# A change to a kernel

A Trainium2 kernel in Tile. Each change is traced through the code before it is run; then its result is given, and at the end why.

## The inputs

From the reference program:

~~~python
D_MODEL = 1024
BATCH = 1
SEQ = 512
DEPTH = 1
ROPE_THETA = 10000.0
NORM_EPS = 1e-6
GN_EPS = 1e-5
RET_HEADS = 4
RET_DK = 64
RET_DV = 128
RET_CHUNK = 128
NSA_HEADS = 8
NSA_KV_HEADS = 2
NSA_DK = 64
NSA_GROUP = NSA_HEADS // NSA_KV_HEADS
CMP_BLOCK = 32
CMP_STRIDE = 16
CMP_HID = 256
SLC_BLOCK = 64
SLC_TOPK = 16
SLC_LOCAL = 2
WINDOW = 512
NSA_QBLOCK = 128
SEL_BIG = 1e9
NEG = -1e30
D_RET = RET_HEADS * RET_DV
D_NSA = NSA_HEADS * NSA_DK
D_MIX = D_RET + D_NSA
RET_QK = RET_HEADS * RET_DK
NSA_KV = NSA_KV_HEADS * NSA_DK
NSA_GATES = 3 * NSA_HEADS
SPLITS = [RET_QK, RET_QK, D_RET, D_RET, D_NSA] + [NSA_KV] * 6 + [NSA_GATES]
IN_COLS = sum(SPLITS)
D_FF = 2816
CONV_WIDTH = 3
kernel_name = 'hybrid_retention_nsa_convffn_sandwich'
_drawn_inputs = setup_inputs
def setup_inputs(seed: int = 0) -> dict:
    key = jax.random.key(seed)
    ks = jax.random.split(key, 20)
    L = DEPTH
    def nrm(k, shape, scale):
        return jax.random.normal(k, shape, jnp.float32) * scale
    def gain(k, shape):
        return 1.0 + 0.02 * jax.random.normal(k, shape, jnp.float32)
    return {
        'x': nrm(ks[0], (BATCH, SEQ, D_MODEL), 1.0),
        'norm_mix_pre': gain(ks[1], (L, D_MODEL)),
        'w_in': nrm(ks[2], (L, D_MODEL, IN_COLS), D_MODEL ** -0.5),
        'ret_gn_w': gain(ks[3], (L, D_RET)),
        'cmp_k_pos': nrm(ks[4], (L, CMP_BLOCK, NSA_DK), 0.02),
        'cmp_k_w1': nrm(ks[5], (L, CMP_BLOCK * NSA_DK, CMP_HID), (CMP_BLOCK * NSA_DK) ** -0.5),
        'cmp_k_w2': nrm(ks[6], (L, CMP_HID, NSA_DK), CMP_HID ** -0.5),
        'cmp_v_pos': nrm(ks[7], (L, CMP_BLOCK, NSA_DK), 0.02),
        'cmp_v_w1': nrm(ks[8], (L, CMP_BLOCK * NSA_DK, CMP_HID), (CMP_BLOCK * NSA_DK) ** -0.5),
        'cmp_v_w2': nrm(ks[9], (L, CMP_HID, NSA_DK), CMP_HID ** -0.5),
        'w_out': nrm(ks[10], (L, D_MIX, D_MODEL), D_MIX ** -0.5),
        'norm_mix_post': gain(ks[11], (L, D_MODEL)),
        'norm_ffn_pre': gain(ks[12], (L, D_MODEL)),
        'ffn_w_up': nrm(ks[13], (L, D_MODEL, 2 * D_FF), D_MODEL ** -0.5),
        'ffn_conv': nrm(ks[14], (L, CONV_WIDTH, 2 * D_FF), CONV_WIDTH ** -0.5),
        'ffn_w_down': nrm(ks[15], (L, D_FF, D_MODEL), D_FF ** -0.5),
        'norm_ffn_post': gain(ks[16], (L, D_MODEL)),
    }
def setup_inputs(seed=0):
    import zlib
    import numpy as np
    out = dict(_drawn_inputs(seed))
    spreads = {}
    factors = {'ret_gn_w': 3.929,
     'cmp_k_pos': 64.0,
     'cmp_v_pos': 6.579,
     'norm_mix_post': 3.439,
     'norm_ffn_pre': 3.483,
     'norm_ffn_post': 17.482}
    for name, (base, spread) in spreads.items():
        noise = np.random.default_rng([zlib.crc32(name.encode()), seed]).standard_normal(out[name].shape)
        drawn = base * np.exp(spread * noise) if base else spread * noise
        out[name] = __import__('jax').numpy.asarray(drawn.astype(out[name].dtype))
    for name, factor in factors.items():
        out[name] = (out[name] * factor).astype(out[name].dtype)
    return out
~~~

## The kernel

This version passes the check below.

~~~python
from contextlib import ExitStack
import numpy as np
import concourse.bacc as bacc
import concourse.bass as bass
import concourse.tile as tile
from concourse import mybir
F32 = mybir.dt.float32
F32R = mybir.dt.float32r
AF = mybir.ActivationFunctionType
ALU = mybir.AluOpType
AX = mybir.AxisListType
P = 128
D = 1024
S = 512
NT = 4
KT = 8
DFF = 2816
NF = DFF // P
NCMP = 31
NEG = -1e30
RH = 4
GELU_C = 0.7978845608028654
ORDER = (0, 1, 2, 3)
FILL = (14, 15, 16)
SCALE = "AD"
def _rope_tables(pos, dim):
    inv = 1.0 / (10000.0 ** (np.arange(0, dim, 2, dtype=np.float32) / np.float32(dim)))
    ang = pos.astype(np.float32)[:, None] * inv.astype(np.float32)[None, :]
    c, s = np.cos(ang).astype(np.float32), np.sin(ang).astype(np.float32)
    return np.concatenate([c, c], 1), np.concatenate([-s, s], 1)
class _Pack:
    def __init__(self):
        self.parts, self.off, self.n = [], {}, 0
    def add(self, name, a):
        a = np.ascontiguousarray(a, dtype=np.float32).reshape(P, -1)
        self.off[name] = (self.n, a.shape[1])
        self.parts.append(a)
        self.n += a.shape[1]
    def array(self):
        return np.ascontiguousarray(np.concatenate(self.parts, 1))
def _constants():
    pk = _Pack()
    pk.add("ident", np.eye(P))
    c, s = _rope_tables(np.arange(S), 64)
    pk.add("C", c.reshape(NT, P, 64).transpose(1, 0, 2))
    pk.add("S", s.reshape(NT, P, 64).transpose(1, 0, 2))
    i = np.arange(P)
    tri = np.zeros((P, S))
    tri[:, S - P:] = np.where(i[None, :] <= i[:, None], 0.0, NEG)
    pk.add("mask", tri)
    pk.add("rmask", np.where(i[:, None] <= i[None, :], 1.0, 0.0))
    end = np.arange(32) * 16 + 31
    tok = np.arange(S).reshape(NT, P).T
    ok = end[None, None, :] <= tok[:, :, None]
    pk.add("cadd", np.where(ok, 0.0, NEG))
    pk.add("cmul", np.where(ok, 1.0, 0.0))
    gam = 1.0 - 2.0 ** (-5.0 - np.arange(RH, dtype=np.float64))
    pk.add("ks", gam[None, :] ** (-(i[:, None] + 1.0)) / 8.0)
    xi = gam[None, :] ** (i[:, None] + 1.0)
    pk.add("xi", xi)
    pk.add("xi2", xi * xi)
    pk.add("gC", np.stack([np.repeat(gam[2 * p:2 * p + 2] ** 128.0, 64) for p in range(2)], 1))
    cc, cs = _rope_tables(np.tile(end, 4), 64)
    pk.add("Cc", cc)
    pk.add("Sc", cs)
    return pk
def _layout(inp):
    f = lambda n: np.asarray(inp[n])
    x = f("x")[0]
    d = {"x": np.ascontiguousarray(x)}
    d["xT"] = np.ascontiguousarray(x.T.reshape(4, 2, P, S).transpose(0, 2, 1, 3))
    w = f("w_in")[0]
    o = np.cumsum([0, 256, 256, 512, 512, 512, 128, 128, 128, 128, 128, 128, 24])
    rq, rk, rv, rg, nq, kcm, vcm, ksl, vsl, kwn, vwn, ng = [w[:, o[i]:o[i + 1]] for i in range(12)]
    def kpack(m, n):
        k, c = m.shape
        return np.ascontiguousarray(m.reshape(k // (P * n), n, P, c).transpose(0, 2, 1, 3))
    for name, cols in (("w_rg", [rg]), ("w_k", [ksl, kwn, kcm, vcm]), ("w_v", [vsl, vwn, ng]),
                       ("w_nq", [nq]), ("w_rqk", [rq, rk]), ("w_rv", [rv])):
        d[name] = kpack(np.concatenate(cols, 1), 2)
    for kv in "kv":
        m = f(f"cmp_{kv}_w1")[0].reshape(2, 16, 64, 256).transpose(0, 2, 1, 3).reshape(P, 16, 256)
        d[f"w1{kv}"] = np.ascontiguousarray(m.reshape(P, 4, 4, 256).transpose(1, 0, 2, 3))
    wo = f("w_out")[0]
    ret = wo[:512]
    nsa = wo[512:].reshape(2, 2, 2, 64, D).transpose(0, 2, 1, 3, 4).reshape(512, D)
    wo = np.concatenate([ret, nsa], 0)
    d["wo0"] = kpack(wo[:, :512], 2)
    d["wo1"] = kpack(wo[:, 512:], 2)
    up = f("ffn_w_up")[0].reshape(KT, P, 2, NF, P)
    d["wup"] = np.ascontiguousarray(up.transpose(3, 2, 1, 0, 4))
    d["wdn"] = np.ascontiguousarray(f("ffn_w_down")[0].reshape(NF, P, 1, D))
    d["bcast"] = np.stack([f("norm_mix_post")[0], f("norm_ffn_pre")[0], f("norm_ffn_post")[0]], 0)
    d["gnw"] = np.ascontiguousarray(f("ret_gn_w"))
    d["nw"] = np.ascontiguousarray(f("norm_mix_pre")[0].reshape(KT, P).T)
    sm = _Pack()
    pos = np.stack([f(f"cmp_{kv}_pos")[0].reshape(2, 16, 64).transpose(0, 2, 1).reshape(P, 16) for kv in "kv"], 1)
    sm.add("pos", pos)
    sm.add("cw", f("ffn_conv")[0].reshape(3, 2 * NF, P).transpose(2, 1, 0))
    for kv in "kv":
        sm.add(f"w2{kv}", f(f"cmp_{kv}_w2")[0].reshape(2, P, 64).transpose(1, 0, 2))
    d["small"] = sm.array()
    cn = _constants()
    d["consts"] = cn.array()
    return d, sm.off, cn.off
PE, ACT, DVE, POOL, SP = "tensor", "scalar", "vector", "gpsimd", "sync"
WAIT = {PE: (0, 197, 197, 197, 100), ACT: (275, 34, 142, 195, 100), DVE: (210, 150, 127, 160, 100),
        POOL: (205, 61, 60, 95, 100), SP: (160, 160, 160, 160, 0)}
WAIT = {a: dict(zip((PE, ACT, DVE, POOL, SP), w)) for a, w in WAIT.items()}
OUTS = ("out", "accum_out", "ap")
class _Op:
    __slots__ = ("idx", "alts", "rank", "deps", "nwait", "users", "news", "tiles", "start", "end", "eng", "ready", "gelu")
class _Plan:
    def __init__(self, nc):
        self.nc, self.ops, self.slots, self.hist, self.order_of = nc, [], {}, {}, {}
        self.rank = 0
    def engine(self, *names):
        plan = self
        class proxy:
            def __getattr__(self, method):
                return lambda *a, **k: plan.record(names, method, a, k)
        return proxy()
    def tile(self, pool, shape, dt, name, tag, bufs):
        t = pool.tile(shape, dt, name=name, tag=tag, bufs=bufs)
        self.slots[t.tensor.name] = (tag, bufs)
        return t
    @staticmethod
    def region(ap):
        row = ap.ap[0][0]
        p0, f0 = divmod(ap.offset, row) if row else (0, ap.offset)
        parts = ((1 << ap.ap[0][1]) - 1) << p0
        if bass.MemoryType.PSUM in str(ap.space):
            return 1, 1
        offs = np.array([f0])
        for st, n in ap.ap[1:]:
            if st:
                offs = (offs[:, None] + st * np.arange(n)[None, :]).reshape(-1)
        bits = np.zeros(int(offs.max()) + 1, np.uint8)
        bits[offs] = 1
        return parts, int.from_bytes(np.packbits(bits, bitorder="little").tobytes(), "little")
    def record(self, names, method, a, k):
        return self.add({n: (method, a, k) for n in names})
    def add(self, alts):
        op = _Op()
        method, a, k = next(iter(alts.values()))
        op.idx, op.rank = len(self.ops), (self.rank, len(self.ops))
        op.alts = {n: (*x, self.cost(n, *x)) for n, x in alts.items()}
        op.gelu = next((x for x in list(a) + list(k.values()) if x in (AF.Gelu_apprx_tanh, AF.Exp, AF.Tanh)), None)
        op.deps, op.users, op.news, op.tiles = {}, [], [], set()
        acc = [(x, i == 0 or n in OUTS) for i, (n, x) in enumerate([(str(i), x) for i, x in enumerate(a)] + list(k.items()))
               if isinstance(x, bass.AP)]
        for ap, w in acc:
            name = ap.tensor.name
            if name not in self.slots:
                continue
            op.tiles.add(name)
            if name not in self.hist:
                self.hist[name] = []
                op.news.append(name)
                self.order_of[name] = len(self.order_of)
            pm, fm = self.region(ap)
            keep = []
            for e in self.hist[name]:
                j, w2, pm2, fm2 = e
                hit = pm & pm2 and fm & fm2
                if hit and (w or w2) and j != op.idx:
                    op.deps[j] = op.deps.get(j, False) or (w2 and not w)
                if not (w and hit and not (pm2 & ~pm) and not (fm2 & ~fm)):
                    keep.append(e)
            keep.append((op.idx, w, pm, fm))
            self.hist[name] = keep
        self.ops.append(op)
        return op
    @staticmethod
    def cost(eng, method, a, k):
        size = lambda ap: int(np.prod([n for _, n in ap.ap[1:]]))
        aps = [x for x in list(a) + list(k.values()) if isinstance(x, bass.AP)]
        n = max(size(x) for x in aps[:2]) if len(aps) > 1 else size(aps[0])
        psum = any(bass.MemoryType.PSUM in str(x.space) for x in aps)
        ptr = [x for x in aps[1:] if size(x) == 1]
        if method == "dma_start":
            return 475.0
        if method == "memset":
            return 60 + n / 2.0
        if eng == PE:
            if method == "transpose":
                return 110.0
            m, n = size(a[1]), size(a[2])
            if a[1].dtype == F32:
                return max(4 * n / 2.4, 2 * m / 1.2) + 4
            return max(n / 2.4 + 3, m / 1.2)
        if eng == ACT:
            return (52 if psum else 93) + 0.834 * n + 93 * len(ptr)
        if eng == DVE:
            if method == "reciprocal":
                return 60 + 8.4 * n
            if method in ("tensor_scalar", "tensor_copy") and not psum:
                return 62 + n / 1.92 + 65 * len(ptr)
            return 69 + n / 0.96 + (60 * len(ptr) if method == "scalar_tensor_tensor" else 0)
        if k.get("op") == ALU.pow:
            return 400 + 140.0 * n
        return 70 + (2.25 if method == "tensor_tensor" else 3.5) * n
    def schedule(self):
        ops = self.ops
        users = {}
        for op in ops:
            for t in op.tiles:
                users[t] = users.get(t, 0) + 1
        queue, free = {}, {}
        for op in ops:
            op.nwait = len(op.deps)
            op.ready = 560.0
            for j in op.deps:
                ops[j].users.append(op)
            for t in op.news:
                tag, bufs = self.slots[t]
                queue.setdefault(tag, []).append(t)
                free.setdefault(tag, [(0.0, SP)] * bufs)
        live = set()
        head = {tag: 0 for tag in queue}
        tend = {}
        clock = {PE: 0.0, ACT: 0.0, DVE: 0.0, POOL: 0.0, SP: 0.0}
        avail = {e: [] for e in clock}
        table, dma = None, 0.0
        order = []
        def release(op):
            for e in op.alts:
                avail[e].append(op)
        for op in ops:
            if not op.nwait:
                release(op)
        def slot(op, e):
            at = 0.0
            seen = {}
            for t in sorted(op.tiles - live, key=self.order_of.get):
                tag = self.slots[t][0]
                i = seen.get(tag, 0)
                q = queue[tag]
                if head[tag] + i >= len(q) or q[head[tag] + i] != t or i >= len(free[tag]):
                    return None
                f, by = free[tag][i]
                at = max(at, f + WAIT[by][e] if f else 0.0)
                seen[tag] = i + 1
            return at
        while len(order) < len(ops):
            best = None
            for e, now in clock.items():
                pick = None
                for op in avail[e]:
                    at = op.ready
                    if not op.tiles <= live:
                        s = slot(op, e)
                        if s is None:
                            continue
                        at = max(at, s)
                    at = max(at, now)
                    key = (at if at > now else now, op.rank)
                    if pick is None or key < pick[0]:
                        pick = (key, op, at)
                if pick and (best is None or pick[2] < best[2]):
                    best = (e, pick[1], pick[2])
            if best is None:
                raise RuntimeError("no operation can go next")
            e, op, at = best
            method, a, k, cost = op.alts[e]
            if e == ACT and op.gelu is not None:
                kind = op.gelu == AF.Gelu_apprx_tanh
                if table is not None and table != kind:
                    cost += 1283
                table = kind
            op.eng, op.start, op.end = e, at, at + cost
            clock[e] = op.end
            if method == "dma_start":
                nbytes = a[0].size() * 4 if callable(a[0].size) else a[0].size * 4
                dma = max(dma, op.end) + nbytes / 350.0
                op.end = dma + 2000
            for x in op.alts:
                avail[x].remove(op)
            for t in op.tiles - live:
                tag = self.slots[t][0]
                free[tag].pop(0)
                head[tag] += 1
            live |= op.tiles
            for t in op.tiles:
                users[t] -= 1
                tend[t] = max(tend.get(t, (0.0, SP)), (op.end, e))
                if not users[t]:
                    tag = self.slots[t][0]
                    free[tag].append(tend[t])
                    free[tag].sort()
            for u in op.users:
                for x in u.alts:
                    u.ready = max(u.ready, op.end + WAIT[e][x])
                u.nwait -= 1
                if not u.nwait:
                    release(u)
            order.append(op)
        self.order = order
        return order
    def emit(self, tc):
        _Plan.last = self
        with tc.manual_schedule():
            for op in self.schedule():
                method, a, k, _ = op.alts[op.eng]
                i = getattr(getattr(self.nc, op.eng), method)(*a, **k)
                op.ready = i.ins.name
def _body(ctx, tc, io, out, soff, coff):
    nc = tc.nc
    cp = ctx.enter_context(tc.tile_pool(name="cp", bufs=1))
    st = ctx.enter_context(tc.tile_pool(name="st", bufs=4))
    gp = ctx.enter_context(tc.tile_pool(name="gp", bufs=1))
    pp = ctx.enter_context(tc.tile_pool(name="pp", bufs=1, space=bass.MemoryType.PSUM))
    plan = _Plan(nc)
    pe, act, dve, pool, sync = (plan.engine(e) for e in (PE, ACT, DVE, POOL, SP))
    dve_pool = plan.engine(DVE, POOL)
    cnt = [0]
    def nm(s):
        cnt[0] += 1
        return f"{s}_{cnt[0]}"
    def s4(shape, dt=F32, n="s"):
        return plan.tile(gp, shape, dt, nm(n), "s4", 18)
    def k8(shape, dt=F32, n="k"):
        return plan.tile(gp, shape, dt, nm(n), "k8", 5)
    def s2(shape, dt=F32, n="t"):
        return plan.tile(gp, shape, dt, nm(n), "s2", 6)
    def f2(shape, dt=F32, n="t"):
        return plan.tile(gp, shape, dt, nm(n), "f2", 6)
    def pt(shape, dt=F32, n="P"):
        return plan.tile(gp, shape, dt, nm(n), "P", 8)
    def small(shape, dt=F32, n="ce"):
        return plan.tile(gp, shape, dt, nm(n), "ce", 4)
    def tiny(shape, n="y"):
        return plan.tile(gp, shape, F32, nm(n), "tiny", 16)
    def keep(shape, dt=F32, n="c"):
        n = nm(n)
        return plan.tile(cp, shape, dt, n, n, 1)
    def acc(n="acc"):
        return plan.tile(pp, [P, 512], F32, nm(n), "acc", 4)
    def mps(n="m"):
        return plan.tile(pp, [P, 512], F32, nm(n), "m", 3)
    def pvps(n="pv"):
        return plan.tile(pp, [P, 512], F32, nm(n), "pv", 1)
    def copy(o, i, scale=None, engs="A"):
        k = {} if scale is None else {"scale": scale}
        alts = {}
        if "A" in engs:
            alts[ACT] = ("activation", (o, i, AF.Copy), k)
        for c, e in (("D", DVE), ("P", POOL)):
            if c in engs and scale is None:
                alts[e] = ("tensor_copy", (o, i), {})
            elif c in engs:
                alts[e] = ("tensor_scalar", (o, i, scale, None), {"op0": ALU.mult})
        plan.add(alts)
    def f(ap):
        return ap.bitcast(F32)
    taken = [0]
    def nextw(src, a, b, eng=dve, wide=False):
        raw = plan.tile(st, [P, a, b], F32, nm("raw"), "raw", 2)
        first = taken[0] == 0
        parts = [slice(q, q + 1) for q in range(a)] if first else [slice(0, a)]
        taken[0] += 1
        for q in parts:
            (act if first and q.start == 0 else sync).dma_start(raw[:, q], src[:, q])
        if wide:
            both = k8([P, 2, a, b], F32R, "wb")
            wh, wl = both[:, 0], both[:, 1]
        else:
            wh = plan.tile(st, [P, a, b], F32R, nm("wh"), "wh", 3)
            wl = plan.tile(st, [P, a, b], F32R, nm("wl"), "wl", 3)
        for q in parts:
            copy(wh[:, q], raw[:, q], engs="AD" if first else "A")
            eng.tensor_tensor(wl[:, q], raw[:, q], f(wh[:, q]), op=ALU.subtract)
        return wh, wl
    sm = keep([P, io["small"].shape[1]], F32, "sm")
    xh, xl = [], []
    nw = keep([P, KT], F32, "nw")
    mhalf = keep([P, 8], F32, "mhalf")
    pool.memset(mhalf, -0.5)
    act.activation(tiny([P, 8], "warm"), mhalf, AF.Exp)
    warm = keep([P, 512], mybir.dt.bfloat16, "warm")
    dve.memset(warm, 0.0)
    wps = pvps("warm")
    for _ in range(10):
        pe.matmul(wps, warm[:, 0:P], warm, start=True, stop=True)
    cn = keep([P, io["consts"].shape[1]], F32, "cn")
    def load_x(j):
        raw = s4([P, 2, S], n="xraw")
        for a in range(2):
            sync.dma_start(raw[:, a, :], io["xT"][j, :, a, :])
            if j == 0 and a == 0:
                sync.dma_start(nw, io["nw"])
        h, l = s4([P, 2, S], F32R, "xh"), s4([P, 2, S], F32R, "xl")
        for a in range(2):
            sc = nw[:, 2 * j + a:2 * j + a + 1]
            copy(h[:, a, :], raw[:, a, :], scale=sc)
            dve.scalar_tensor_tensor(l[:, a, :], raw[:, a, :], sc, f(h[:, a, :]), op0=ALU.mult, op1=ALU.subtract)
        xh.append(h)
        xl.append(l)
    def C(name):
        o, n = coff[name]
        return cn[:, o:o + n]
    def M(name):
        o, n = soff[name]
        return sm[:, o:o + n]
    ident = C("ident")
    ropeC = C("C").rearrange("p (t d) -> p t d", t=NT)
    ropeS = C("S").rearrange("p (t d) -> p t d", t=NT)
    gnw = keep([P, 512], F32, "gnw")
    def rsqrt(o, var, n):
        pool.tensor_tensor(o, var, mhalf[:, :n], op=ALU.pow)
    ss = keep([P, 4], F32, "ss")
    rstd = keep([P, 4], F32, "rstd")
    nrstd = keep([P, 4], F32, "nrstd")
    hrstd = keep([P, 4], F32, "hrstd")
    ksr = keep([P, 4, RH], F32, "ksr")
    def input_squares():
        for t in range(NT):
            raw = s4([P, D], n="xnat")
            sync.dma_start(raw, io["x"][t * P:(t + 1) * P, :])
            act.activation(raw, raw, AF.Square, accum_out=ss[:, t:t + 1])
    def input_norm():
        sync.dma_start(cn, io["consts"])
        sync.dma_start(sm, io["small"])
        sync.dma_start(gnw, io["gnw"].to_broadcast([P, 512]))
        dve.tensor_scalar(ss, ss, 1.0 / D, 1e-6, op0=ALU.mult, op1=ALU.add)
        rsqrt(rstd, ss, 4)
        dve.tensor_scalar(nrstd, rstd, -1.0, None, op0=ALU.mult)
        dve.tensor_scalar(hrstd, rstd, 0.5, None, op0=ALU.mult)
        dve.tensor_tensor(ksr, rstd.unsqueeze(2).to_broadcast([P, 4, RH]),
                          C("ks").unsqueeze(1).to_broadcast([P, 4, RH]), op=ALU.mult)
    def mm3(o, ah, al, bh, bl, start, stop):
        pe.matmul(o, ah, bh, start=start, stop=False)
        pe.matmul(o, ah, bl, start=False, stop=False)
        pe.matmul(o, al, bh, start=False, stop=stop)
    class Chunk:
        def __init__(self, src, lh, ll, ncols, evac):
            self.src, self.lh, self.ll, self.n, self.evac = src, lh, ll, ncols, evac
            self.acc = [acc() for _ in range(NT)]
        def part(self, js, each=None, wide=False):
            W = {j: nextw(self.src[j], 2, self.n, wide=wide) for j in js}
            if 3 in js:
                order = [(j, a, t) for t in range(NT) for j in js for a in range(2)]
            else:
                order = [(j, a, t) for j in js for a in range(2) for t in range(NT)]
            for j, a, t in order:
                wh, wl = W[j]
                ts = slice(t * P, (t + 1) * P)
                mm3(self.acc[t][:, :self.n], self.lh[j][:, a, ts], self.ll[j][:, a, ts], wh[:, a, :], wl[:, a, :],
                    j == 0 and a == 0, j == 3 and a == 1)
                if j == 3 and a == 1:
                    self.evac(t, self.acc[t])
        def run(self):
            for j in range(4):
                self.part([j])
    def rope(o, xr, nh, t, outdup=False, split=None, eng=dve):
        temp = f2
        ct = ropeC[:, t, :].unsqueeze(1)
        st_ = ropeS[:, t, :].unsqueeze(1)
        a = f2([P, nh, 64], n="ra")
        b = f2([P, nh, 64], n="rb")
        eng.tensor_tensor(a, xr, ct.to_broadcast([P, nh, 64]), op=ALU.mult)
        eng.tensor_tensor(b[:, :, 0:32], xr[:, :, 32:64], st_[:, :, 0:32].to_broadcast([P, nh, 32]), op=ALU.mult)
        eng.tensor_tensor(b[:, :, 32:64], xr[:, :, 0:32], st_[:, :, 32:64].to_broadcast([P, nh, 32]), op=ALU.mult)
        if outdup:
            eng.tensor_tensor(o, a.unsqueeze(2).to_broadcast([P, nh, 2, 64]),
                              b.unsqueeze(2).to_broadcast([P, nh, 2, 64]), op=ALU.add)
        elif split:
            for i, o in enumerate(split):
                eng.tensor_tensor(o.rearrange("p (h d) -> p h d", h=4), a[:, 4 * i:4 * i + 4, :],
                                  b[:, 4 * i:4 * i + 4, :], op=ALU.add)
        else:
            eng.tensor_tensor(o, a, b, op=ALU.add)
    def transpose4(bank, src):
        m = bank("tp").rearrange("p (a b) -> p a b", a=4)
        for q in range(4):
            pe.transpose(m[:, q, :], src(q), ident)
        return m
    G = []
    def ev_rg(t, a):
        g = G[0][:, t, :]
        th = f2([P, 512], n="th")
        act.activation(th, a, AF.Tanh, scale=hrstd[:, t:t + 1])
        copy(g, a, scale=hrstd[:, t:t + 1])
        dve.scalar_tensor_tensor(g, th, 1.0, g, op0=ALU.add, op1=ALU.mult)
        dve_pool.tensor_tensor(g, g, gnw, op=ALU.mult)
    KH, KL = k8([P, 4, S], F32R, "KH"), k8([P, 4, S], F32R, "KL")
    TC = [k8([P, 16, 2, 2, 32], F32R, "Tc") for _ in range(2)]
    for kv in range(2):
        pool.memset(f(TC[kv][64:128, :, :, :, 31:32]), 0.0)
    pos = M("pos").rearrange("p (a j) -> p a j", a=2)
    kbuf, qbuf = [None] * NT, [None] * NT
    def ev_k(t, a):
        xr = pt([P, 4, 64], n="xr")
        copy(xr, a[:, 0:256].rearrange("p (h d) -> p h d", h=4), scale=rstd[:, t:t + 1])
        kcd = pt([P, 4, 2, 64], n="kcd")
        copy(kcd, a[:, 256:512].rearrange("p (h d) -> p h d", h=4).unsqueeze(2).to_broadcast([P, 4, 2, 64]),
             scale=rstd[:, t:t + 1])
        kbuf[t] = xr, kcd
    def post_k(t):
        ts = slice(t * P, (t + 1) * P)
        xr, kcd = kbuf[t]
        kd = f2([P, 4, 2, 64], n="kd")
        rope(kd, xr, 4, t, outdup=True)
        m = transpose4(mps, lambda q: kd[:, q, :, :].rearrange("p a d -> p (a d)"))
        copy(KH[:, :, ts], m)
        dve.tensor_tensor(KL[:, :, ts], m, f(KH[:, :, ts]), op=ALU.subtract)
        m = transpose4(mps, lambda q: kcd[:, q, :, :].rearrange("p a d -> p (a d)"))
        U = f2([P, 4, 8, 16], n="U")
        mv = m.rearrange("p (kv g) (n j) -> p kv (g n) j", kv=2, j=16)
        Uv = U.rearrange("p (kv g) n j -> p kv (g n) j", kv=2)
        for kv in range(2):
            dve.tensor_tensor(Uv[:, kv], mv[:, kv], pos[:, kv, :].unsqueeze(1).to_broadcast([P, 16, 16]), op=ALU.add)
        for kv in range(2):
            for half in range(2):
                n0, u0 = 8 * t - half, 0
                if n0 < 0:
                    n0, u0 = 0, 1
                n1 = 8 * t + 8 - half
                r = slice(64 * half, 64 * half + 64)
                src = U[r, 2 * kv:2 * kv + 2, u0:8, :]
                hi = TC[kv][r, :, 0, :, n0:n1].rearrange("p j g n -> p g n j")
                lo = TC[kv][r, :, 1, :, n0:n1].rearrange("p j g n -> p g n j")
                copy(hi, src)
                dve.tensor_tensor(lo, src, f(hi), op=ALU.subtract)
    VV = [s4([P, 2, 4, 2, 64], F32R, "VV") for _ in range(2)]
    igates = keep([P, NT, 3, 8], F32, "igates")
    def ev_v(t, a):
        av = a[:, 0:256].rearrange("p (h d) -> p h d", h=4)
        v = VV[t // 2][:, t % 2]
        copy(v[:, :, 0, :], av, scale=rstd[:, t:t + 1])
        dve.scalar_tensor_tensor(v[:, :, 1, :], av, rstd[:, t:t + 1], f(v[:, :, 0, :]), op0=ALU.mult, op1=ALU.subtract)
        g = igates[:, t].rearrange("p a b -> p (a b)")
        act.activation(g, a[:, 256:280], AF.Exp, scale=nrstd[:, t:t + 1])
        dve.tensor_scalar(g, g, 1.0, None, op0=ALU.add)
    TQ = [s4([P, 4, 2, P], F32R, "TQ") for _ in range(NT)]
    def ev_nq(t, a):
        xr = pt([P, 8, 64], n="xr")
        copy(xr, a.rearrange("p (h d) -> p h d", h=8), scale=rstd[:, t:t + 1])
        qbuf[t] = xr
    def post_nq(t):
        qn = f2([P, 8, 64], n="qn")
        rope(qn, qbuf[t], 8, t)
        m = transpose4(mps, lambda q: qn[:, 2 * q:2 * q + 2, :].rearrange("p a d -> p (a d)"))
        for e in range(2):
            r = slice(64 * e, 64 * e + 64)
            z = slice(64 - 64 * e, 128 - 64 * e)
            copy(TQ[t][r, :, e, :], m[r])
            dve.tensor_tensor(TQ[t][z, :, e, :], m[r], f(TQ[t][r, :, e, :]), op=ALU.subtract)
    KC = keep([P, 2, 64], F32R, "KC")
    VC = keep([P, 2, 4, 2, 64], F32R, "VC")
    pool.memset(f(VC), 0.0)
    cbank = []
    def compress_mm(kv, j4):
        if len(cbank) <= kv:
            cbank.append((mps if kv else pvps)("cacc"))
        a = cbank[kv][:, 0:256]
        wh, wl = nextw(io["w1v" if kv else "w1k"][j4], 4, 256, eng=dve_pool)
        for jj in range(4):
            j = 4 * j4 + jj
            lhs = TC[kv][:, j].rearrange("p a g n -> p (a g n)")
            pe.matmul(a, lhs, wh[:, jj, :], start=j == 0, stop=False)
            pe.matmul(a, lhs, wl[:, jj, :], start=False, stop=j == 15)
    def compress():
        tmp = f2([64, 512], n="ctmp")
        hid = f2([64, 512], n="hid")
        u = f2([64, 512], n="cu")
        for kv in range(2):
            c = slice(256 * kv, 256 * kv + 256)
            copy(tmp[:, c], cbank[kv][64:128, 0:256])
            dve.tensor_tensor(hid[:, c], cbank[kv][0:64, 0:256], tmp[:, c], op=ALU.add)
        dve.tensor_tensor(u, hid, hid, op=ALU.mult)
        dve.tensor_scalar(u, u, 0.044715, 1.0, op0=ALU.mult, op1=ALU.add)
        dve.tensor_tensor(u, u, hid, op=ALU.mult)
        act.activation(u, u, AF.Tanh, scale=GELU_C)
        dve.scalar_tensor_tensor(hid, u, 1.0, hid, op0=ALU.add, op1=ALU.mult)
        m = mps("hT")
        for q in range(4):
            pe.transpose(m[:, q * 64:q * 64 + 64], hid[:, q * P:(q + 1) * P], ident[:64, :64])
        hk = f2([P, 2, 64], n="hidT")
        dve.tensor_scalar(hk.rearrange("p a n -> p (a n)"), m[:, 0:128], 0.5, None, op0=ALU.mult)
        hv = f2([P, 2, 2, 4, 32], n="hidT")
        for hc in range(2):
            src = m[:, 128 + hc * 64:192 + hc * 64].rearrange("p (g n) -> p g n", g=2)
            dve.tensor_scalar(hv[:, hc], src.unsqueeze(2).to_broadcast([P, 2, 4, 32]), 0.5, None, op0=ALU.mult)
        w2k, w2v = (M(n).rearrange("p (a d) -> p a d", a=2) for n in ("w2k", "w2v"))
        o = mps("kvc")
        for hc in range(2):
            pe.matmul(o[0:64, 0:64], hk[:, hc, :], w2k[:, hc, :], start=hc == 0, stop=hc == 1)
        for g in range(2):
            for hc in range(2):
                pe.matmul(o[:, 64 + g * 64:128 + g * 64], hv[:, hc, g].rearrange("p a n -> p (a n)"), w2v[:, hc, :],
                          start=hc == 0, stop=hc == 1)
        ra, rb = small([64, 64], n="ra"), small([64, 64], n="rb")
        cc, cs = C("Cc"), C("Sc")
        dve.tensor_tensor(ra, o[0:64, 0:64], cc[0:64], op=ALU.mult)
        dve.tensor_tensor(rb[:, 0:32], o[0:64, 32:64], cs[0:64, 0:32], op=ALU.mult)
        dve.tensor_tensor(rb[:, 32:64], o[0:64, 0:32], cs[0:64, 32:64], op=ALU.mult)
        kd = small([64, 2, 64], n="kcdup")
        dve.tensor_tensor(kd, ra.unsqueeze(1).to_broadcast([64, 2, 64]),
                          rb.unsqueeze(1).to_broadcast([64, 2, 64]), op=ALU.add)
        ov = o[:, 64:192].rearrange("p (g d) -> p g d", g=2)
        for h in range(4):
            r = slice(32 * h, 32 * h + 32)
            copy(VC[r, :, h, 0, :], ov[r])
            dve.tensor_tensor(VC[r, :, h, 1, :], ov[r], f(VC[r, :, h, 0, :]), op=ALU.subtract)
        m2 = mps("kcT")
        pe.transpose(m2[:, 0:64], kd.rearrange("p a d -> p (a d)"), ident[:64, :64])
        copy(KC[:, 0, :], m2[:, 0:64])
        dve.tensor_tensor(KC[:, 1, :], m2[:, 0:64], f(KC[:, 0, :]), op=ALU.subtract)
    y32 = [s4([P, 2, S], n="y32") for _ in range(2)]
    cadd = C("cadd").rearrange("p (t n) -> p t n", t=NT)
    cmul = C("cmul").rearrange("p (t n) -> p t n", t=NT)
    mask = C("mask")
    class Unit:
        def __init__(self, g, qb):
            self.g, self.qb, self.N = g, qb, P * (qb + 1)
            self.qts = [TQ[qb][:, 2 * g + h // 2, h % 2, :] for h in range(4)]
            self.sums, self.rr, self.nmx = tiny([P, 12], "sums"), tiny([P, 12], "rr"), tiny([P, 8], "nmx")
            self.gt = igates[:, qb, :, 4 * g:4 * g + 4]
            self.Ps, self.pv = [None, None], None
        def gate(self, b):
            s = slice(4 * b, 4 * b + 4)
            r = self.rr[:, s]
            dve.scalar_tensor_tensor(r, self.sums[:, s], 1e-30, self.gt[:, b, :], op0=ALU.max, op1=ALU.mult)
            dve.reciprocal(r, r)
        def soft(self, b):
            N, Ps = self.N, []
            self.Ps[b] = Ps
            n = 512 // N if N <= 256 else 1
            def score(h0):
                m = mps("s")[:, :n * N].rearrange("p (h k) -> p h k", h=n)
                pg = pt([P, n, N], n="P")
                for i in range(n):
                    pe.matmul(m[:, i, :], self.qts[h0 + i], KH[:, 2 * b + self.g, :N], start=True, stop=False)
                    pe.matmul(m[:, i, :], self.qts[h0 + i], KL[:, 2 * b + self.g, :N], start=False, stop=True)
                for i in range(n):
                    c = 4 * b + h0 + i
                    dve.tensor_tensor_reduce(pg[:, i, :], m[:, i, :], mask[:, S - N:], scale=-0.125, scalar=3e38,
                                             op0=ALU.add, op1=ALU.min, accum_out=self.nmx[:, c:c + 1])
                    act.activation(pg[:, i, :], pg[:, i, :], AF.Exp, bias=self.nmx[:, c:c + 1], scale=-1.0,
                                   accum_out=self.sums[:, 4 + c:5 + c])
                    Ps.append(pg[:, i, :])
                if h0 + n == 4:
                    self.gate(b + 1)
                    for i in range(4):
                        sc = self.rr[:, 4 * (b + 1) + i:4 * (b + 1) + i + 1]
                        copy(Ps[i], Ps[i], scale=sc, engs=SCALE)
            for h in range(0, 4, n):
                score(h)
        def out(self, b):
            if self.pv is None:
                self.pv = pvps()
            Ps, parts = self.Ps[b], {}
            def trans(kb):
                m = transpose4(mps, lambda h: Ps[h][:, kb * P:(kb + 1) * P])
                ph, pl = s2([P, 4, P], F32R, "ph"), s2([P, 4, P], F32R, "pl")
                copy(ph, m)
                dve.tensor_tensor(pl, m, f(ph), op=ALU.subtract)
                parts[kb] = ph, pl
            def pvmm(kb):
                ph, pl = parts[kb]
                v = VV[kb // 2][:, kb % 2, 2 * b + self.g].rearrange("p a d -> p (a d)")
                last = b == 1 and kb == self.qb
                pe.matmul(self.pv, v, ph.rearrange("p a b -> p (a b)"), start=b == 0 and kb == 0, stop=False)
                pe.matmul(self.pv, v, pl.rearrange("p a b -> p (a b)"), start=False, stop=last)
            for kb in range(self.qb + 1):
                trans(kb)
                if kb > 0:
                    pvmm(kb - 1)
            pvmm(self.qb)
        def csoft(self):
            g, qb = self.g, self.qb
            m = mps("cs").rearrange("p (h n) -> p h n", n=32)
            for h in range(4):
                pe.matmul(m[:, h, :], self.qts[h], KC[:, 0, 32 * g:32 * g + 32], start=True, stop=False)
                pe.matmul(m[:, h, :], self.qts[h], KC[:, 1, 32 * g:32 * g + 32], start=False, stop=True)
            e = small([P, 4, 32])
            mx = tiny([P, 4], "cmx")
            dve.tensor_tensor(e, m[:, 0:4, :], cadd[:, qb, :].unsqueeze(1).to_broadcast([P, 4, 32]), op=ALU.add)
            dve.tensor_reduce(mx, e, axis=AX.X, op=ALU.max)
            dve.tensor_tensor(e, e, mx.unsqueeze(2).to_broadcast([P, 4, 32]), op=ALU.subtract)
            act.activation(e, e, AF.Exp, scale=0.125)
            dve.tensor_tensor(e, e, cmul[:, qb, :].unsqueeze(1).to_broadcast([P, 4, 32]), op=ALU.mult)
            dve.tensor_reduce(self.sums[:, 0:4], e, axis=AX.X, op=ALU.add)
            self.gate(0)
            dve.tensor_tensor(e, e, self.rr[:, 0:4].unsqueeze(2).to_broadcast([P, 4, 32]), op=ALU.mult)
            self.e = e
        def cout(self):
            m = mps("ct")
            pe.transpose(m[:, 0:P], self.e.rearrange("p h n -> p (h n)"), ident)
            ch, cl = small([P, P], F32R, "ch"), small([P, P], F32R, "cl")
            copy(ch, m[:, 0:P])
            dve.tensor_tensor(cl, m[:, 0:P], f(ch), op=ALU.subtract)
            for h in range(4):
                vc = VC[:, self.g, h].rearrange("p a d -> p (a d)")
                for c in (ch, cl):
                    pe.matmul(self.pv[:, h * P:(h + 1) * P], vc, c, start=False, stop=False)
        def finish(self):
            g, ts = self.g, slice(self.qb * P, self.qb * P + P)
            lo = s2([64, 512], n="pvl")
            copy(lo, self.pv[64:128, :])
            for q in range(2):
                dve.tensor_tensor(y32[g][64 * q:64 * q + 64, :, ts],
                                  self.pv[0:64, 256 * q:256 * q + 256].rearrange("p (a b) -> p a b", a=2),
                                  lo[:, 256 * q:256 * q + 256].rearrange("p (a b) -> p a b", a=2), op=ALU.add)
    RN, RQ, RK, RV, rets, yns, rdefer = [], [], [], [], [], [], []
    def ret_alloc():
        RQ.append(s4([P, NT, 2, P], n="RQ"))
        RK.append(k8([P, NT, 2, 2, P], n="RK"))
        pool.memset(RK[0][0:64, :, :, 1, :], 0.0)
        pool.memset(RK[0][64:128, :, :, 0, :], 0.0)
        RV.append(k8([P, NT, 512], n="RV"))
        RN.append(s4([P, NT, 256], n="RN"))
        G.append(k8([P, NT, 512], n="G"))
    def ev_rqk(t, a):
        xr = f2([P, 8, 64], n="xr")
        copy(xr[:, 0:4, :], a[:, 0:256].rearrange("p (h d) -> p h d", h=4), scale=rstd[:, t:t + 1])
        dve.tensor_tensor(xr[:, 4:8, :], a[:, 256:512].rearrange("p (h d) -> p h d", h=4),
                          ksr[:, t, :].unsqueeze(2).to_broadcast([P, 4, 64]), op=ALU.mult)
        kn, qn = RN[0][:, t, :], f2([P, 256], n="rqn")
        rope(xr, xr, 8, t, split=(qn, kn), eng=dve_pool)
        def later():
            m = transpose4(acc, lambda q: (qn, kn)[q // 2][:, (q % 2) * P:(q % 2 + 1) * P])
            copy(RQ[0][:, t], m[:, 0:2, :])
            for q in range(2):
                r = slice(64 * q, 64 * q + 64)
                copy(RK[0][r, t, :, q, :], m[r, 2:4, :])
        rdefer.append(later)
    def ev_rv(t, a):
        copy(RV[0][:, t, :], a, scale=rstd[:, t:t + 1])
    yh, yl = [], []
    def y_alloc():
        for _ in range(4):
            yh.append(s4([P, 2, S], F32R, "yh"))
            yl.append(s4([P, 2, S], F32R, "yl"))
    ST = keep([P, 2, 2, P], F32, "ST")
    pool.memset(ST, 0.0)
    gC = C("gC")
    def ret_a(t):
        rq, rk, rv = RQ[0][:, t], RK[0][:, t], RV[0][:, t, :]
        m = acc("rs").rearrange("p (h i) -> p h i", h=4)
        for h in range(4):
            pe.matmul(m[:, h, :], rk[:, h // 2, h % 2, :], rq[:, h // 2, :], start=True, stop=True)
        sT = f2([P, 4, P], n="sT")
        dve.tensor_tensor(sT, m, C("rmask").unsqueeze(1).to_broadcast([P, 4, P]), op=ALU.mult)
        o = acc("ro").rearrange("p (h e) -> p h e", h=4)
        for h in range(4):
            pe.matmul(o[:, h, :], sT[:, h, :], rv[:, h * P:(h + 1) * P], start=True, stop=t == 0)
            if t > 0:
                pe.matmul(o[:, h, :], rq[:, h // 2, :], ST[:, h // 2, h % 2, :], start=False, stop=True)
        if t < 3:
            kvp = acc("kv").rearrange("p (a b e) -> p a b e", a=2, b=2)
            for p in range(2):
                pe.matmul(kvp[:, p].rearrange("p b e -> p (b e)"), RN[0][:, t, p * P:(p + 1) * P],
                          rv[:, 256 * p:256 * p + 256], start=True, stop=True)
            for q in range(2):
                r = slice(64 * q, 64 * q + 64)
                if t > 0:
                    dve.tensor_tensor(ST[r, :, q, :], kvp[r, :, q, :], ST[r, :, q, :], op=ALU.add)
                else:
                    dve.tensor_copy(ST[r, :, q, :], kvp[r, :, q, :])
            for p in range(2):
                dve.tensor_scalar(ST[:, p], ST[:, p], gC[:, p:p + 1], None, op0=ALU.mult)
        bs, mv = tiny([P, 4, 6], "bs"), tiny([P, 4, 2], "mv")
        for h in range(4):
            dve.bn_stats(bs[:, h, :], o[:, h, :])
            dve.bn_aggr(mv[:, h, :], bs[:, h, :])
        rs = tiny([P, 4], "rs")
        dve.tensor_tensor(rs, mv[:, :, 1], C("xi2"), op=ALU.mult)
        dve.tensor_scalar(rs, rs, 1e-5, None, op0=ALU.add)
        rsqrt(rs, rs, 4)
        pool.tensor_tensor(rs, rs, C("xi"), op=ALU.mult)
        gv = G[0][:, t, :].rearrange("p (h e) -> p h e", h=4)
        dve_pool.tensor_tensor(gv, gv, rs.unsqueeze(2).to_broadcast([P, 4, P]), op=ALU.mult)
        rets.append((o, mv, gv))
    def ret_n(t):
        o, mv, gv = rets[t]
        yn = f2([P, 4, P], n="yn")
        yns.append(yn)
        for h in range(4):
            dve.scalar_tensor_tensor(yn[:, h, :], o[:, h, :], mv[:, h, 0:1], gv[:, h, :], op0=ALU.subtract,
                                     op1=ALU.mult)
    def ret_b(t):
        ts = slice(t * P, (t + 1) * P)
        m = transpose4(acc, lambda q: yns[t][:, q, :])
        for p in range(2):
            copy(yh[p][:, :, ts], m[:, 2 * p:2 * p + 2, :])
            dve.tensor_tensor(yl[p][:, :, ts], m[:, 2 * p:2 * p + 2, :], f(yh[p][:, :, ts]), op=ALU.subtract)
    def y_nsa(g, qb):
        ts = slice(qb * P, qb * P + P)
        copy(yh[2 + g][:, :, ts], y32[g][:, :, ts])
        dve.tensor_tensor(yl[2 + g][:, :, ts], y32[g][:, :, ts], f(yh[2 + g][:, :, ts]), op=ALU.subtract)
    mix = []
    sm2 = keep([P, NT, 2], F32, "sm2")
    junk = keep([P, 512], mybir.dt.bfloat16, "junk")
    def ev_wo0(t, a):
        mix.append(s4([P, D], n="mix"))
        dve.tensor_tensor(mix[t][:, 0:512], a, wpost[:, 0:512], op=ALU.mult)
        act.activation(junk, a, AF.Square, accum_out=sm2[:, t, 0:1])
    ck = Chunk(io["w_k"], xh, xl, 512, ev_k)
    for j in range(4):
        if j == 3:
            input_squares()
        load_x(j)
        if j == 3:
            input_norm()
        ck.part([j])
    cq = Chunk(io["w_nq"], xh, xl, 512, ev_nq)
    for t in range(NT):
        cq.part([t])
        post_k(t)
    cv = Chunk(io["w_v"], xh, xl, 280, ev_v)
    for t in range(NT):
        cv.part([t])
        post_nq(t)
    ret_alloc()
    cr = Chunk(io["w_rqk"], xh, xl, 512, ev_rqk)
    for t in range(NT):
        cr.part([t])
        compress_mm(0, t)
        compress_mm(1, t)
    compress()
    units = [Unit(g, qb) for qb in ORDER for g in range(2)]
    steps = [(u, b) for u in units for b in range(2)]
    for i, ((u, b), (w, c)) in enumerate(zip(steps + [(None, 0)], [(None, 0)] + steps)):
        plan.rank = 10 + i / 2
        if u:
            u.soft(b)
            if b == 1:
                u.csoft()
        if w:
            w.out(c)
            if c == 0:
                w.cout()
            else:
                w.finish()
    plan.rank = FILL[0]
    Chunk(io["w_rv"], xh, xl, 512, ev_rv).run()
    plan.rank = FILL[1]
    for op in rdefer:
        op()
    Chunk(io["w_rg"], xh, xl, 512, ev_rg).run()
    plan.rank = FILL[2]
    y_alloc()
    for t in range(NT + 1):
        if t < NT:
            ret_a(t)
        if t > 0:
            ret_n(t - 1)
            ret_b(t - 1)
    plan.rank = 20
    wpost = s4([P, D], n="wpost")
    sync.dma_start(wpost, io["bcast"][0:1, :].to_broadcast([P, D]))
    c0 = Chunk(io["wo0"], yh, yl, 512, ev_wo0)
    c0.part([0])
    c0.part([1])
    plan.rank = 18
    for u in units:
        y_nsa(u.g, u.qb)
    plan.rank = 30
    c0.part([2, 3])
    wpre = s4([P, D], n="wpre")
    sync.dma_start(wpre, io["bcast"][1:2, :].to_broadcast([P, D]))
    w1p = [nextw(io["wo1"][j], 2, 512, wide=j == 3) for j in range(4)]
    h2h = [k8([P, 4, S], F32R, "h2h") for _ in range(2)]
    h2l = [k8([P, 4, S], F32R, "h2l") for _ in range(2)]
    x2 = []
    hns = [None] * NT
    def wo1(t):
        ts = slice(t * P, (t + 1) * P)
        a = acc("wo1")
        for j in range(4):
            for b in range(2):
                mm3(a, yh[j][:, b, ts], yl[j][:, b, ts], w1p[j][0][:, b, :], w1p[j][1][:, b, :],
                    j == 0 and b == 0, j == 3 and b == 1)
        act.activation(junk, a, AF.Square, accum_out=sm2[:, t, 1:2])
        r = tiny([P, 6], "r1")
        dve.tensor_tensor(r[:, 0:1], sm2[:, t, 0:1], sm2[:, t, 1:2], op=ALU.add)
        dve.tensor_scalar(r[:, 0:1], r[:, 0:1], 1.0 / D, 1e-6, op0=ALU.mult, op1=ALU.add)
        rsqrt(r[:, 1:2], r[:, 0:1], 1)
        xr = s4([P, D], n="xres")
        sync.dma_start(xr, io["x"][ts, :])
        x2.append(mix[t])
        dve.tensor_tensor(mix[t][:, 512:1024], a, wpost[:, 512:1024], op=ALU.mult)
        for c in range(2):
            cs = slice(512 * c, 512 * c + 512)
            dve.scalar_tensor_tensor(mix[t][:, cs], mix[t][:, cs], r[:, 1:2], xr[:, cs], op0=ALU.mult, op1=ALU.add)
            act.activation(xr[:, cs], mix[t][:, cs], AF.Square, accum_out=r[:, 4 + c:5 + c])
        dve.tensor_tensor(r[:, 2:3], r[:, 4:5], r[:, 5:6], op=ALU.add)
        dve.tensor_scalar(r[:, 2:3], r[:, 2:3], 1.0 / D, 1e-6, op0=ALU.mult, op1=ALU.add)
        rsqrt(r[:, 3:4], r[:, 2:3], 1)
        for c in range(2):
            cs = slice(512 * c, 512 * c + 512)
            dve.scalar_tensor_tensor(xr[:, cs], mix[t][:, cs], r[:, 3:4], wpre[:, cs], op0=ALU.mult, op1=ALU.mult)
        hns[t] = xr
    def h2(t):
        ts = slice(t * P, (t + 1) * P)
        for q in range(2):
            m = transpose4(mps, lambda k: hns[t][:, (4 * q + k) * P:(4 * q + k + 1) * P])
            copy(h2h[q][:, :, ts], m)
            dve.tensor_tensor(h2l[q][:, :, ts], m, f(h2h[q][:, :, ts]), op=ALU.subtract)
    cw = M("cw").rearrange("p (c w) -> p c w", w=3)
    acts = [s4([P, 2, S], n="act") for _ in range(NF // 2)]
    def up(a, w, c0, c1):
        wh, wl = w
        for k in range(KT):
            bh, bl = h2h[k // 4][:, k % 4, c0:c1], h2l[k // 4][:, k % 4, c0:c1]
            pe.matmul(a[:, c0:c1], wh[:, k, :], bh, start=k == 0, stop=False)
            pe.matmul(a[:, c0:c1], wh[:, k, :], bl, start=False, stop=False)
            pe.matmul(a[:, c0:c1], wl[:, k, :], bh, start=False, stop=k == KT - 1)
    def conv(a, i):
        v = pt([P, S], n="v")
        copy(v, a, scale=cw[:, i, 2:3])
        dve.scalar_tensor_tensor(v[:, 1:], a[:, :S - 1], cw[:, i, 1:2], v[:, 1:], op0=ALU.mult, op1=ALU.add)
        dve.scalar_tensor_tensor(v[:, 2:], a[:, :S - 2], cw[:, i, 0:1], v[:, 2:], op0=ALU.mult, op1=ALU.add)
        return v
    def glu(i, ag, av):
        g = conv(ag, i)
        act.activation(g, g, AF.Gelu_apprx_tanh)
        v = conv(av, NF + i)
        dve.tensor_tensor(acts[i // 2][:, i % 2, :], g, v, op=ALU.mult)
    for t in range(NT):
        wo1(t)
        h2(t)
    ws = [nextw(io["wup"][i // 2, i % 2], KT, P, wide=i == 3) for i in range(4)]
    ab = [acc("up") for _ in range(4)]
    for c0 in (0, 256):
        for i in range(4):
            up(ab[i], ws[i], c0, c0 + 256)
    glu(0, ab[0], ab[1])
    glu(1, ab[2], ab[3])
    for i in range(2, NF):
        ag, av = acc("ug"), acc("uv")
        up(ag, nextw(io["wup"][i, 0], KT, P), 0, S)
        up(av, nextw(io["wup"][i, 1], KT, P), 0, S)
        glu(i, ag, av)
    wfin = s4([P, D], n="wfin")
    sync.dma_start(wfin, io["bcast"][2:3, :].to_broadcast([P, D]))
    dacc = [[acc("d"), acc("d")] for t in range(2)]
    dacc += [[mps("d"), mps("d")], [mps("d"), pvps("d")]]
    TAIL = 4
    def split_act(k):
        src = acts[k // 2][:, k % 2, :]
        ah, al = pt([P, S], F32R, "ah"), pt([P, S], F32R, "al")
        copy(ah, src)
        dve.tensor_tensor(al, src, f(ah), op=ALU.subtract)
        return ah, al
    def down(t, k, A, W):
        ts = slice(t * P, (t + 1) * P)
        (ah, al), (wh, wl) = A, W
        for c in range(2):
            cs = slice(c * 512, c * 512 + 512)
            mm3(dacc[t][c], ah[:, ts], al[:, ts], wh[:, 0, cs], wl[:, 0, cs], k == 0, k == NF - 1)
    for k in range(NF - TAIL):
        W = nextw(io["wdn"][k], 1, D)
        A = split_act(k)
        for t in range(NT):
            down(t, k, A, W)
    tail = []
    for k in range(NF - TAIL, NF):
        tail.append((split_act(k), nextw(io["wdn"][k], 1, D, wide=k >= NF - 1)))
    for t in range(NT):
        ts = slice(t * P, (t + 1) * P)
        for c in range(2):
            cs = slice(c * 512, c * 512 + 512)
            for q in range(TAIL):
                (ah, al), (wh, wl) = tail[q]
                mm3(dacc[t][c], ah[:, ts], al[:, ts], wh[:, 0, cs], wl[:, 0, cs], False, q == TAIL - 1)
        s = tiny([P, 4], "fs")
        os = [f2([P, 512], n="o") for c in range(2)]
        for c in range(2):
            act.activation(junk, dacc[t][c], AF.Square, scale=D ** -0.5, accum_out=s[:, c:c + 1])
            dve.tensor_tensor(os[c], dacc[t][c], wfin[:, c * 512:c * 512 + 512], op=ALU.mult)
        dve.scalar_tensor_tensor(s[:, 2:3], s[:, 0:1], 1e-6, s[:, 1:2], op0=ALU.add, op1=ALU.add)
        rsqrt(s[:, 3:4], s[:, 2:3], 1)
        for c in range(2):
            cs = slice(c * 512, c * 512 + 512)
            dve.scalar_tensor_tensor(os[c], os[c], s[:, 3:4], x2[t][:, cs], op0=ALU.mult, op1=ALU.add)
            sync.dma_start(out[ts, cs], os[c])
    plan.emit(tc)
def kernel(**inputs):
    from concourse.bass_utils import run_bass_kernel_spmd
    arrays, soff, coff = _layout(inputs)
    nc = bacc.Bacc("TRN2", target_bir_lowering=False, num_devices=1)
    io = {k: nc.dram_tensor(k, v.shape, F32, kind="ExternalInput").ap() for k, v in arrays.items()}
    out = nc.dram_tensor("out_0_dram", (S, D), F32, kind="ExternalOutput").ap()
    with tile.TileContext(nc) as tc, ExitStack() as ctx:
        _body(ctx, tc, io, out, soff, coff)
    r = run_bass_kernel_spmd(nc, [arrays], core_ids=[0])
    return r.results[0]["out_0_dram"].reshape(1, S, D)
~~~

## The check

Each version is built for the chip and then run in the instruction-level simulator with its race detector on. The run must end, and the outputs must be finite and agree with the reference within bounds. A version can fail by a data race, a semaphore race, a deadlock, NaN or inf, wrong values, a read of memory that it has not written, or a refusal by the build. The simulator fills memory that was never written with NaN and refuses most reads of bytes that still belong to an earlier tile. Tile gives a tile its slot at its first write; tiles of one tag take their slots in the order in which the code first writes them, while other ready work may be reordered; a deadlock over slots is found when the kernel is built.

## Change 1, to the kernel above

~~~diff
--- before.py
+++ after.py
@@ -383,12 +383,15 @@
     for _ in range(10):
         pe.matmul(wps, warm[:, 0:P], warm, start=True, stop=True)
     cn = keep([P, io["consts"].shape[1]], F32, "cn")
+    xraw, xnat = [], []
     def load_x(j):
-        raw = s4([P, 2, S], n="xraw")
+        xraw.append(s4([P, 2, S], n="xraw"))
         for a in range(2):
-            sync.dma_start(raw[:, a, :], io["xT"][j, :, a, :])
+            sync.dma_start(xraw[j][:, a, :], io["xT"][j, :, a, :])
             if j == 0 and a == 0:
                 sync.dma_start(nw, io["nw"])
+    def split_x(j):
+        raw = xraw[j]
         h, l = s4([P, 2, S], F32R, "xh"), s4([P, 2, S], F32R, "xl")
         for a in range(2):
             sc = nw[:, 2 * j + a:2 * j + a + 1]
@@ -415,13 +418,11 @@
     ksr = keep([P, 4, RH], F32, "ksr")
     def input_squares():
         for t in range(NT):
-            raw = s4([P, D], n="xnat")
-            sync.dma_start(raw, io["x"][t * P:(t + 1) * P, :])
+            raw = xnat[t]
             act.activation(raw, raw, AF.Square, accum_out=ss[:, t:t + 1])
     def input_norm():
         sync.dma_start(cn, io["consts"])
         sync.dma_start(sm, io["small"])
-        sync.dma_start(gnw, io["gnw"].to_broadcast([P, 512]))
         dve.tensor_scalar(ss, ss, 1.0 / D, 1e-6, op0=ALU.mult, op1=ALU.add)
         rsqrt(rstd, ss, 4)
         dve.tensor_scalar(nrstd, rstd, -1.0, None, op0=ALU.mult)
@@ -436,8 +437,8 @@
         def __init__(self, src, lh, ll, ncols, evac):
             self.src, self.lh, self.ll, self.n, self.evac = src, lh, ll, ncols, evac
             self.acc = [acc() for _ in range(NT)]
-        def part(self, js, each=None, wide=False):
-            W = {j: nextw(self.src[j], 2, self.n, wide=wide) for j in js}
+        def part(self, js, pre=None):
+            W = {j: pre or nextw(self.src[j], 2, self.n) for j in js}
             if 3 in js:
                 order = [(j, a, t) for t in range(NT) for j in js for a in range(2)]
             else:
@@ -705,6 +706,7 @@
                                   lo[:, 256 * q:256 * q + 256].rearrange("p (a b) -> p a b", a=2), op=ALU.add)
     RN, RQ, RK, RV, rets, yns, rdefer = [], [], [], [], [], [], []
     def ret_alloc():
+        sync.dma_start(gnw, io["gnw"].to_broadcast([P, 512]))
         RQ.append(s4([P, NT, 2, P], n="RQ"))
         RK.append(k8([P, NT, 2, 2, P], n="RK"))
         pool.memset(RK[0][0:64, :, :, 1, :], 0.0)
@@ -798,13 +800,22 @@
         dve.tensor_tensor(mix[t][:, 0:512], a, wpost[:, 0:512], op=ALU.mult)
         act.activation(junk, a, AF.Square, accum_out=sm2[:, t, 0:1])
     ck = Chunk(io["w_k"], xh, xl, 512, ev_k)
+    load_x(0)
+    w01 = [nextw(io["w_k"][0], 2, 512)]
+    load_x(1)
+    w01.append(nextw(io["w_k"][1], 2, 512))
+    load_x(2)
+    load_x(3)
+    for t in range(NT):
+        xnat.append(s4([P, D], n="xnat"))
+        sync.dma_start(xnat[t], io["x"][t * P:(t + 1) * P, :])
     for j in range(4):
-        if j == 3:
+        split_x(j)
+        ck.part([j], pre=w01[j] if j < 2 else None)
+        if j == 2:
             input_squares()
-        load_x(j)
-        if j == 3:
+        elif j == 3:
             input_norm()
-        ck.part([j])
     cq = Chunk(io["w_nq"], xh, xl, 512, ev_nq)
     for t in range(NT):
         cq.part([t])
~~~

### Trace

1. The hunks in order.
 - `load_x` keeps only the DMAs and appends to `xraw`; new `split_x` writes `xh`/`xl` (tag `s4`, 18 buffers).
 - `input_squares` loses its allocation and DMA and takes `xnat[t]`.
 - `input_norm` loses the `gnw` DMA.
 - `Chunk.part` takes `pre` in place of `each`/`wide`, so `nextw` may be called earlier (tags `raw` 2, `wh` 3, `wl` 3).
 - `ret_alloc` gains the `gnw` DMA.
 - The driver loads all of `xT`, two weight chunks and four `xnat` first. Then per j it runs `split_x(j)`, `ck.part([j], ...)`, `input_squares()` when j is 2 and `input_norm()` when j is 3.

2. Does `s4` still fit? First accesses are recorded as `xraw` 0..3, `xnat` 0..3, then `xh`,`xl` for j = 0..3. That is 4 + 4 + 8 = 16 of 18. `VV` takes slots 17 and 18 later, and `TQ` needs slots freed by `xraw`. The last user of `xraw[j]` is the `scalar_tensor_tensor` in `split_x(j)`, and the last user of `xnat[t]` is its Square; both come well before `TQ`. The old order also held up to 16 such tiles, so the count matches and nothing stalls on this tag.

3. Do the early weights fit their tags? `nextw(io["w_k"][0], 2, 512)` takes raw 1, wh 1, wl 1; the second call takes raw 2, wh 2, wl 2. The j = 2 call takes wh 3 and wl 3, and reuses a `raw` slot once the subtraction that reads it is done. The j = 3 call needs wh 1, which is freed after the matmuls of chunk 0. Those matmuls need `xh[0]`, `xl[0]` and the acc banks, none of which waits on chunk 3. No circle of slots forms.

4. Is `first` still meaningful in `nextw`? `taken[0] == 0` holds for the call on `w_k[0]`, as before, giving two parts, one issued from `act` and one from `sync`. Both are closed by the same recorded dependencies through `raw`.

5. Is `pre or nextw(...)` sound? `pre` is a tuple of two access patterns, so its truth is that of a non-empty tuple. For j = 0 it gives `w01[0]`, for j = 1 `w01[1]`, for j = 2 and 3 `None`, so `nextw` runs. `wh, wl = W[j]` unpacks either. Other callers, such as `cq.part([t])`, `self.part([j])` and `c0.part([2, 3])`, pass no `wide`, so removing it breaks no call.

6. Who writes `nw` before `split_x(0)`? `load_x(0)` records `sync.dma_start(nw, io["nw"])` at a == 0, ahead of every `sc = nw[...]` read. The plan and Tile record a write then a read, which closes this one.

7. Who writes `gnw` before its reader? The reader is `dve_pool.tensor_tensor(g, g, gnw, op=ALU.mult)` in `ev_rg`, recorded under `FILL[1]`. `ret_alloc()` is called before the `w_rqk` chunk, hence earlier in recording. The tile is a `keep` with its own slot, so the move is harmless.

8. Are `ss` and the squares in order? `input_squares()` is recorded after `ck.part([2])` and writes `ss[:, t:t + 1]` for t = 0..3 from `xnat[t]`, whose DMAs are recorded above the loop. `input_norm()` reads `ss` one trip later. This chain is complete.

9. Who writes `rstd` before its first read? The writer is `rsqrt(rstd, ss, 4)`, which sits in `input_norm`. Follow the loop. Trip j = 0: `split_x(0)`, `ck.part([0])`; `3 in js` is false and no `evac` is reached. Trips 1 and 2 likewise, since `if j == 3 and a == 1:` guards `self.evac`. Trip j = 3: `split_x(3)`, then `ck.part([3])`, where the order is t outermost and after j = 3, a = 1 of each t it calls `self.evac(t, self.acc[t])`, which is `ev_k`.

10. `ev_k` records at once `copy(xr, a[:, 0:256]..., scale=rstd[:, t:t + 1])` and the same for `kcd`. Nothing is deferred here; only `post_k` runs later. So eight ACT reads of `rstd`, two for each t, are recorded before `elif j == 3: input_norm()` is reached. In the old loop `input_norm()` stood ahead of `ck.part([j])`, so the write came first.

11. Could the plan reorder this so that the write leads? In `add`, the `rstd` access from the activation is a read: its position is beyond the first and its keyword is `scale`, not in `OUTS`. With no entry in `hist` it makes no dependency. When the `pow` op comes, `hit and (w or w2)` is true against those reads, so the writer gains dependencies on the readers. The schedule must therefore emit all eight reads first, whatever the clocks say. `emit` calls them in that order, so Tile sees reads of `rstd` with no prior write.

12. Could something else have filled those bytes? `rstd = keep([P, 4], F32, "rstd")` has a tag of its own with one buffer in `cp`, with no memset and no other writer. The bytes of columns 0..3 are unwritten at the read. Tile gives a slot at the first write, so the tile has not even been given one by a write at that point.

13. Do `cn` and `sm` suffer too? `ident` and `pos` are read in `post_k`, recorded after `input_norm()`; `ksr`, `nrstd` and `hrstd` are read in still later chunks. Those are written in time, so `rstd` alone is at fault.

14. Weighing: slots, weights, `nw` and `gnw` are all sound. The scale operand of the `ev_k` copies reads `rstd` before any write, on every schedule, because the plan turns the intended write-then-read into read-then-write. The forecast is a read of never-written memory, met when the first `ev_k` copy is built or run. NaN in `xr` would be only the consequence of the same read, should it be let through.

Verdict before the run: it reads memory that it has not written, or goes out of bounds (chance of passing: 3 in 100).

### Result

The version read memory that it had not written, or went out of bounds.

~~~text
RuntimeError: Attempt to read data for sbuf tensor rstd_10_76 (id: 14) accessed memory that's uninitialized
~~~

## Trying a fix

Steps 9 to 12 found it: `rstd_10` is the tenth `nm` name, the `rstd` tile; 76 and id 14 are likely handle numbers. The repair must record `input_norm()` before `ck.part([3])`, whose `ev_k` reads `rstd`. Squares and early loads can stay.

~~~diff
--- before.py
+++ after.py
@@ -812,9 +812,9 @@
     for j in range(4):
         split_x(j)
+        if j == 3:
+            input_norm()
         ck.part([j], pre=w01[j] if j < 2 else None)
         if j == 2:
             input_squares()
-        elif j == 3:
-            input_norm()
     cq = Chunk(io["w_nq"], xh, xl, 512, ev_nq)
     for t in range(NT):
~~~

The squares are recorded on trip 2 and `input_norm()` on trip 3 ahead of `ck.part([3])`, so `pow` writes `rstd` before the eight `ev_k` reads, which now depend on it. No tile is added: `s4` still starts with 16 of 18 slots, and the `raw`, `wh` and `wl` order is unchanged. The norm waits only on squares, `mhalf` and DMAs, so it closes no circle. A second hidden fault in the early loads is the remaining risk. Chance of passing: 93 in 100.

The patched version passed the check.

The pass confirms that recording `input_norm()` ahead of `ck.part([3])` closes the fault in the simulator; the patched version was not run on a chip. The patch cures the fault and keeps the early loads and the squares after `ck.part([2])`. It gives up only the norm's place behind the last chunk. The call could also stand right after `input_squares()` at j equal to 2. No run tested the move of `gnw` alone.

## Why change 1 failed

`_Plan.add` takes dependencies from recording order: a read recorded before the write gets no edge to it, and the write gets an edge to the read. The rule stands in the code. Before the change, the call of `input_norm()` ahead of `ck.part([j])` protected these copies.

A chip would be harmed too (not run): the emitted program scales the keys by whatever bytes stand in SBUF, so `KH`, `KL` and the compressed inputs come out wrong.

The trace in hindsight. Steps 9 to 11 decided it, and they hold.

Step 2 is false in "`VV` takes slots 17 and 18 later": `post_nq(0)` to `post_nq(2)` touch `TQ[0]` to `TQ[2]` before the first `ev_v` touches `VV`, so the seventeenth and eighteenth tiles of the tag are `TQ[0]` and `TQ[1]`. The conclusion that 18 suffice stands.

Step 12's "has not even been given one by a write" rests on the stated slot rule; the message shows a read of uninitialized bytes.

The patched version keeps the early loads and passes, which settles the doubts on slots, `nw`, `gnw` and early weights, in the simulator.

To carry over. When a call that writes a tile is moved past other code, check whether that code, its callbacks included, records a read of the tile, because a planner that takes dependencies from recording order turns the intended write-then-read into read-then-write.
